# A change to a kernel

A Trainium2 kernel in Tile for eight cores. Each change is traced through the code before it is run; then its result is given, and at the end why.

## The inputs

From the reference program:

~~~python
D_MODEL = 1024
BATCH = 1
SEQ = 2048
DEPTH = 1
GRID_W = 64
D_MIX = D_MODEL
D_ATT = D_MIX // 2
D_HG = D_MIX - D_ATT
ATT_HEADS = 8
ATT_HEAD_DIM = D_ATT // ATT_HEADS
HG_HEADS = 4
HG_HEAD_DIM = D_HG // HG_HEADS
WIN_ROWS_MAX = 8
WIN_COLS = 16
Q_BLOCK_W = 16
K_BLOCK_W = 32
HG_CHUNK = 64
IN_WIDTHS = (D_ATT, D_ATT, D_ATT, D_ATT, D_HG, D_HG, D_HG, D_HG, D_HG)
D_IN = sum(IN_WIDTHS)
LN_EPS = 1e-5
RMS_EPS = 1e-6
DEEPNORM_ALPHA = (2.0 * DEPTH) ** 0.25
DEEPNORM_BETA = (8.0 * DEPTH) ** -0.25
kernel_name = "hymba_natten_hgrn2_deepnorm_encoder"
_first_inputs = setup_float32
_narrow_inputs = setup_float32
~~~

## The kernel

This version passes the check below. Lines that stand in the diff are not repeated here, as marked.

~~~python
import ml_dtypes
import numpy as np
import concourse.bass as bass
from concourse import mybir
from concourse.libnrt import PhysicalAddress, get_dma_mask_from_physical, logical_to_physical_core_id
BF = mybir.dt.bfloat16
F32 = mybir.dt.float32
U16 = mybir.dt.uint16
ACT = mybir.ActivationFunctionType
ALU = mybir.AluOpType
ALPHA = 2.0 ** 0.25
RANKS = [list(range(8))]
POOL = [mybir.EngineType.Pool]
SEG = 389
def input_shard_spec():
    return {"x": (None, ("core_a", "core_b", "hbm"), None)}
def physical(arm, r):
    base = arm.logical - arm.logical % 8
    return logical_to_physical_core_id(base + r, arm.node_id_4, trn_type="TRN2")
def send(cc, arm, r, dst, src, sem):
    phys = physical(arm, r)
    pa = PhysicalAddress.from_phys(phys, node_id=arm.node_id_4)
    cc.remote_dma(dst, src, remote_sem=sem, pid=pa.pnc, routing_id=pa.rid,
                  dma_engine_mask=get_dma_mask_from_physical(int(arm) % 128, phys))
def arrivals(arm, senders):
    return sum(get_dma_mask_from_physical(physical(arm, r), int(arm) % 128).bit_count() for r in senders)
def window_table():
    t = np.full((8, 2, 4, 16, 3, 12, 32), 1e30, np.float32)
    for c in range(8):
        for r in range(4):
            a = 4 * c + r
            row0 = min(max(a - 4, 0), 24)
            for s in range(12):
                if not row0 <= 4 * c - 4 + s < row0 + 8:
                    continue
                for tau, j in enumerate((0, 1, 3)):
                    kc0 = min(max(16 * j - 8, 0), 32)
                    for qc in range(16):
                        col0 = min(max(16 * j + qc - 8, 0), 48)
                        t[c, :, r, qc, tau, s, col0 - kc0:col0 - kc0 + 16] = 0.0
    return t.reshape(8, 128, 3 * 12 * 32).astype(ml_dtypes.bfloat16)
def kernel(tc, ins, outs):
    nc = tc.nc
    x, w_in, w_out = ins["x"][0], ins["w_in"][0], ins["w_out"][0]
    out = outs[0][0]
    pid = nc.sync.partition_id()
    pid_g = nc.gpsimd.partition_id()
    nc.scalar.preload_act_table_set("silu_and_others")
    flip = np.zeros((128, 128), ml_dtypes.bfloat16)
    for p in range(128):
        flip[p, p // 64 * 64 + 63 - p % 64] = 1.0
    flip_d = nc.inline_tensor(flip)
    ident_d = nc.inline_tensor(np.eye(128, dtype=ml_dtypes.bfloat16))
    win_d = nc.inline_tensor(window_table())
    s_i, t_i = np.arange(128)[:, None], np.arange(128)[None, :]
    tri_d = nc.inline_tensor(np.stack([s_i <= t_i, s_i >= t_i], 1).astype(np.uint16))
    vd = nc.dram_tensor("vd", [3, 256, 512], BF)
    rpb_d = nc.dram_tensor("rpb_pad", [4096], BF)
# ... lines 59 to 69 stand in the diff
            D.dma_start(xt[:, i], x[i * 128:(i + 1) * 128, :])
        D.dma_start(ident[:], ident_d[:])
        def load_w(i, src=w_in):
            w_view = src.rearrange("(k p) c -> p k c", p=128)
            t = wp.tile([128, 8, 512], BF, name="w")
# ... lines 75 to 105 stand in the diff
        G.memset(am[:], 0.0)
        ones = tile("ones", [128, 1024])
        G.memset(ones[:], 1.0)
        mean = tile("mean", [128, 128])
        V.memset(mean[:], 1.0 / 128)
# ... lines 111 to 125 stand in the diff
        V.tensor_copy(par[:], pps[:])
        half = tile("half", [128, 36], F32)
        V.tensor_scalar(half[:], par[:, 0:36], 0.5, None, ALU.mult)
        qbias = tile("qbias", [128, 4], F32)
        V.tensor_scalar(qbias[:], par[:, 0:4], -0.125, None, ALU.mult)
        lbt = tile("lbt", [128, 2, 4], F32)
        for d in range(2):
            V.tensor_tensor(lbt[:, d], par[:, 36 + 8 * d:40 + 8 * d], par[:, 40 + 8 * d:44 + 8 * d], ALU.subtract)
        S.activation(lbt[:], lbt[:], ACT.Tanh, scale=0.5)
        c0 = tile("c0", [128, 8], F32)
        c1 = tile("c1", [128, 8], F32)
        c1n = tile("c1n", [128, 8], F32)
        lbf = lbt[:].rearrange("p a b -> p (a b)")
# ... lines 139 to 153 stand in the diff
                for k in range(8):
                    T.matmul(ps[:], lhsT=xT[:, k, i * 128:(i + 1) * 128], rhs=w[:, k, :], start=(k == 0), stop=(k == 7))
                evac(i, ps[:])
        big0 = tile("big0", [128, 2, 2, 1024], F32)
        th = big0[:, 0].rearrange("p d (h t) -> p d h t", h=4)
        lf = big0[:, 1]
        kk = tile("kk", [128, 2, 4, 256])
        big1 = tile("big1", [128, 2, 2050], F32)
        P = big1[:, 0].rearrange("p (d t) -> p d t", d=2)
        xx = big1[:, 1, 0:2048].rearrange("p (d b t) -> p d b t", d=2, b=16)
        Ep = tile("Ep", [128, 2, 1024])
        Em = tile("Em", [128, 2, 1024])
        dd = tile("dd", [128, 2, 32], F32)
        ee = tile("ee", [128, 2, 32], F32)
        gg = tile("gg", [128, 2, 8], F32)
        Fa = tile("Fa", [128, 2, 8, 2], F32)
# ... lines 170 to 200 stand in the diff
            V.tensor_tensor(Fa[:, d, :, 1], e4[:, :, 0], gg[:, d], ALU.mult)
# ... lines 202 to 214 stand in the diff
        for tau in range(3):
            for p in range(4):
# ... lines 217 to 236 stand in the diff
        def load_v(g):
# ... lines 238 to 244 stand in the diff
                left, right = (me - 1) % 8, (me + 1) % 8
                send(cc, arm, left, kT[:, 2], kT[:, 1], sem)
                send(cc, arm, right, kT[:, 0], kT[:, 1], sem)
# ... lines 248 to 302 stand in the diff
        dec = tile("dec", [128, 8], F32)
        V.tensor_tensor(dec[:], RL[:, :, 128], RL[:, :, 129], ALU.add)
        for i in range(7):
# ... lines 306 to 410 stand in the diff
            st = wk.tile([128, 2, 6], F32, name="st")
            for hf in range(2):
                ps = pj.tile([128, 512], F32, name="pj")
                c = slice(hf * 512, hf * 512 + 512)
                T.matmul(ps[:], lhsT=one[:], rhs=bo[:, c], start=True, stop=False)
                for k in range(8):
                    T.matmul(ps[:], lhsT=oT[:, k, i * 128:(i + 1) * 128], rhs=wo[hf][:, k], start=False, stop=(k == 7))
                V.scalar_tensor_tensor(r_[:, c], xt[:, i, c], ALPHA, ps[:], ALU.mult, ALU.add)
                V.bn_stats(st[:, hf], r_[:, c])
            mv = wk.tile([128, 2], F32, name="mv")
            V.bn_aggr(mv[:], st[:].rearrange("p a b -> p (a b)"))
            rstd = wk.tile([128, 1], F32, name="rstd")
            S.activation(rstd[:], mv[:, 1:2], ACT.Ln, bias=eps[:, 1:2])
            S.activation(rstd[:], rstd[:], ACT.Exp, scale=-0.5)
            nb = wk.tile([128, 1], F32, name="nb")
            V.scalar_tensor_tensor(nb[:], mv[:, 0:1], -1.0, rstd[:], ALU.mult, ALU.mult)
            n_ = wk.tile([128, 1024], BF, name="n")
            for hf in range(2):
                c = slice(hf * 512, hf * 512 + 512)
                if hf == 0:
# ... lines 431 to 439 stand in the diff
                    if me != 0:
                        send(cc, arm, 0, recv[i][:, me], recv[i][:, 0], sem)
                    else:
                        cc.wait_entry_barrier(synchronizes=[recv[i][:, 1:8]])
                        cc.wait_inc(sem, arrivals(arm, range(1, 8)), acquire=[recv[i][:, 1:8]])
            with tc.If(pid == 0):
                for r in range(8):
                    D.dma_start(out=out_v[r, i], in_=recv[i][:, r])
~~~

## The check

Each version is built for the chip and then run in the instruction-level simulator with its race detector on. The run must end, and the outputs must be finite and agree with the reference within bounds. A version can fail by a data race, a semaphore race, a deadlock, NaN or inf, wrong values, a read of memory that it has not written, or a refusal by the build. The simulator fills memory that was never written with NaN and refuses most reads of bytes that still belong to an earlier tile. Tile gives a tile its slot at its first write; tiles of one tag take their slots in the order in which the code first writes them, while other ready work may be reordered; a deadlock over slots is found when the kernel is built.

## Change 1, to the kernel above

~~~diff
--- before.py
+++ after.py
@@ -59,11 +59,15 @@
     with tc.sbuf_pool(name="sb", bufs=1) as sb, tc.sbuf_pool(name="wp", bufs=4) as wp, \
             tc.sbuf_pool(name="wk", bufs=2) as wk, \
             tc.psum_pool(name="pj", bufs=2) as pj, tc.psum_pool(name="pa", bufs=2) as pa_, \
-            tc.psum_pool(name="pb", bufs=1) as pb, \
-            tc.manual_schedule(engines={mybir.EngineType.SP}):
+            tc.psum_pool(name="pb", bufs=1) as pb, tc.manual_schedule():
         V, S, G, T, D = nc.vector, nc.scalar, nc.gpsimd, nc.tensor, nc.sync
-        def tile(name, shape, dt=BF, pool=sb):
-            return pool.tile(shape, dt, name=name)
+        def tile(name, shape, dt=BF, tag=None):
+            return sb.tile(shape, dt, name=name, tag=tag or name)
+        def collective(outs):
+            return tc.collective(replica_groups=RANKS, shared_outs=outs, sems=1, alternate_barrier_sems=True)
+        S.dma_start(rpb_d[0:32], ins["rpb"][0].rearrange("a b c -> (a b c)")[0:32])
+        S.dma_start(rpb_d[32:3752], ins["rpb"][0].rearrange("a b c -> (a b c)"))
+        S.dma_start(rpb_d[3752:3816], ins["rpb"][0].rearrange("a b c -> (a b c)")[0:64])
         xt = tile("xt", [128, 2, 1024])
         ident = tile("ident", [128, 128])
         for i in range(2):
@@ -75,31 +79,29 @@
             for h in range(2):
                 D.dma_start(t[:, :, 256 * h:256 * h + 256], w_view[:, :, i * 512 + 256 * h:i * 512 + 256 * h + 256])
             return t
-        w_first = load_w(5)
+        w_zf = load_w(5)
         prow = tile("prow", [56, 128])
         S.dma_start(prow[0:36], ins["b_in"][0].rearrange("(r f) -> r f", f=128))
         S.dma_start(prow[36:44], ins["lb_fwd_logits"].rearrange("l (r f) -> (l r) f", f=128))
         S.dma_start(prow[44:52], ins["lb_bwd_logits"].rearrange("l (r f) -> (l r) f", f=128))
         S.dma_start(prow[52:56], ins["hg_norm_gain"][0].rearrange("(r f) -> r f", f=128))
-        bv = tile("bv", [128, 2, 512])
-        S.dma_start(bv[:, 0], ins["b_in"][0:1, 1024:1536].to_broadcast([128, 512]))
-        S.dma_start(bv[:, 1], ins["b_in"][0:1, 3584:4096].to_broadcast([128, 512]))
-        zero = tile("zero", [1, 64])
-        G.memset(zero[:], 0.0)
-        G.dma_start(rpb_d[0:32].rearrange("(o f) -> o f", o=1), zero[:, 0:32])
-        G.dma_start(rpb_d[3752:3816].rearrange("(o f) -> o f", o=1), zero[:])
-        G.dma_start(rpb_d[32:3752], ins["rpb"][0].rearrange("a b c -> (a b c)"))
-        flips = tile("flips", [128, 128])
-        G.dma_start(flips[:], flip_d[:])
-        segr = sb.tile([128, 4, SEG], BF, name="segr", tag="kbT")
+        segr = tile("segr", [128, 4, SEG], tag="kbT")
         for hh in range(2):
             for r in range(4):
                 src = bass.AP(rpb_d, 32 + hh * 465 + r * 31 - 16, [[1, 16], [930, 4], [1, SEG]])
-                G.dma_start(segr[hh * 64 + r * 16:hh * 64 + r * 16 + 16], src)
+                D.dma_start(segr[hh * 64 + r * 16:hh * 64 + r * 16 + 16], src)
+        flips = tile("flips", [128, 128])
+        G.dma_start(flips[:], flip_d[:])
         win = tile("win", [128, 3, 12, 32])
         G.dma_start(win[:].rearrange("p a b c -> p (a b c)"), win_d[bass.ds(pid_g, 1)].rearrange("o p f -> (o p) f"))
         tri = tile("tri", [128, 2, 128], U16)
         G.dma_start(tri[:], tri_d[:])
+        w_zb = load_w(6)
+        bv = tile("bv", [128, 2, 512])
+        S.dma_start(bv[:, 0], ins["b_in"][0:1, 1024:1536].to_broadcast([128, 512]))
+        S.dma_start(bv[:, 1], ins["b_in"][0:1, 3584:4096].to_broadcast([128, 512]))
+        w_k = load_w(1)
+        w_v = load_w(2)
         qz = tile("qz", [128, 4, 4, 128])
         G.memset(qz[:], 0.0)
         am = tile("am", [128, 2, 4, 2, 128])
@@ -111,15 +113,14 @@
         eps = tile("eps", [128, 2], F32)
         V.memset(eps[:, 0:1], 1e-6)
         V.memset(eps[:, 1:2], 1e-5)
+        one = tile("one", [1, 128])
+        V.memset(one[:], 1.0)
         xT = tile("xT", [128, 8, 256])
         for i in range(2):
             ps = pj.tile([128, 8, 128], BF, name="pj")
             for k in range(8):
                 T.transpose(ps[:, k], xt[:, i, k * 128:(k + 1) * 128], ident[:])
-            if i == 0:
-                V.tensor_copy(xT[:, :, 0:128], ps[:])
-            else:
-                S.copy(xT[:, :, 128:256], ps[:])
+            (S.copy if i else V.tensor_copy)(xT[:, :, 128 * i:128 * i + 128], ps[:])
         pps = pb.tile([128, 56], BF, name="tr", tag="misc")
         T.transpose(pps[:], prow[:], ident[0:56, 0:56])
         par = tile("par", [128, 56], F32)
@@ -139,15 +140,16 @@
         V.tensor_scalar(c0[:], lbf, 0.25, 0.75, ALU.mult, ALU.add)
         V.tensor_scalar(c1[:], lbf, -0.25, 0.25, ALU.mult, ALU.add)
         V.tensor_scalar(c1n[:], lbf, 0.25, -0.25, ALU.mult, ALU.add)
+        def col_pair(w, h, evac):
+            ps = pj.tile([128, 2, 256], F32, name="pj")
+            for c in range(2):
+                col = (2 * h + c) * 128
+                for k in range(8):
+                    T.matmul(ps[:, c], lhsT=w[:, k, col:col + 128], rhs=xT[:, k, :], start=(k == 0), stop=(k == 7))
+                evac(2 * h + c, ps[:, c])
         def proj_T(w, evac):
             for h in range(2):
-                ps = pj.tile([128, 2, 256], F32, name="pj")
-                for c in range(2):
-                    col = (2 * h + c) * 128
-                    for k in range(8):
-                        T.matmul(ps[:, c], lhsT=w[:, k, col:col + 128], rhs=xT[:, k, :], start=(k == 0), stop=(k == 7))
-                for c in range(2):
-                    evac(2 * h + c, ps[:, c])
+                col_pair(w, h, evac)
         def proj_tok(w, evac):
             for i in range(2):
                 ps = pj.tile([128, 512], F32, name="pj")
@@ -170,31 +172,36 @@
         Fb = tile("Fb", [128, 2, 8, 2], F32)
         D2 = tile("D2", [128, 2, 8], F32)
         tot = tile("tot", [128, 8], F32)
+        km = kk[:].rearrange("p d h (b t) -> p d (h b) t", b=2)
+        kx = Em[:].rearrange("p d (b t) -> p d b t", t=128)
+        kb = tile("kb", [128, 2, 8, 128])
+        kl = tile("kl", [128, 2, 4, 128], tag="sd")
         def gate_proj(d, w):
-            proj_T(w, lambda p, ps: S.activation(
-                th[:, d, p], ps, ACT.Tanh, scale=0.5, bias=half[:, 20 + 4 * d + p:21 + 4 * d + p]))
-        def gate_k(d):
-            for p in range(4):
+            def evac(p, ps):
                 hd = 4 * d + p
-                G.tensor_scalar(kk[:, d, p], th[:, d, p], c1n[:, hd:hd + 1], c1[:, hd:hd + 1], ALU.mult, ALU.add)
-        def gates(d):
+                S.activation(th[:, d, p], ps, ACT.Tanh, scale=0.5, bias=half[:, 20 + hd:21 + hd])
+                V.tensor_scalar(kk[:, d, p], th[:, d, p], c1n[:, hd:hd + 1], c1[:, hd:hd + 1], ALU.mult, ALU.add)
+            proj_T(w, evac)
+        def gate_scan(d):
             for p in range(4):
                 hd = 4 * d + p
                 S.activation(lf[:, d, p * 256:(p + 1) * 256], th[:, d, p], ACT.Ln, scale=c1[:, hd:hd + 1], bias=c0[:, hd:hd + 1])
             V.memset(P[:, d, 0:1], 0.0)
             V.tensor_tensor_scan(P[:, d, 1:1025], ones[:], lf[:, d], 0.0, ALU.mult, ALU.add)
+            p32 = P[:, d, 0:1024].rearrange("p (b t) -> p b t", t=32)[:, :, 0]
+            p32n = P[:, d, 1:1025].rearrange("p (b t) -> p b t", t=32)[:, :, 31]
+            V.tensor_tensor(dd[:, d], p32n, p32, ALU.subtract)
             view = P[:, d, 1:1025] if d == 0 else P[:, d, 0:1024]
             ref = P[:, d, 0:1024].rearrange("p (b t) -> p b t", t=64)[:, :, 32:33].to_broadcast([128, 16, 64])
             V.tensor_tensor(xx[:, d], view.rearrange("p (b t) -> p b t", t=64), ref, ALU.subtract)
+        def gate_exp(d):
             xf = xx[:, d].rearrange("p b t -> p (b t)")
+            S.activation(Em[:, d], xf, ACT.Exp, scale=-1.0 if d == 0 else 1.0)
+            S.activation(ee[:, d], dd[:, d], ACT.Exp)
             S.activation(Ep[:, d], xf, ACT.Exp, scale=1.0 if d == 0 else -1.0)
-            S.activation(Em[:, d], xf, ACT.Exp, scale=-1.0 if d == 0 else 1.0)
-            V.tensor_scalar(Ep[:, d], Ep[:, d], 1e17, None, ALU.min)
+        def gate_keys(d):
             V.tensor_scalar(Em[:, d], Em[:, d], 1e17, None, ALU.min)
-            p32 = P[:, d, 0:1024].rearrange("p (b t) -> p b t", t=32)[:, :, 0]
-            p32n = P[:, d, 1:1025].rearrange("p (b t) -> p b t", t=32)[:, :, 31]
-            V.tensor_tensor(dd[:, d], p32n, p32, ALU.subtract)
-            S.activation(ee[:, d], dd[:, d], ACT.Exp)
+            V.tensor_tensor(kk[:, d].rearrange("p h t -> p (h t)"), kk[:, d].rearrange("p h t -> p (h t)"), Em[:, d], ALU.mult)
             e4 = ee[:, d].rearrange("p (b t) -> p b t", t=4)
             V.tensor_tensor(gg[:, d], e4[:, :, 1], e4[:, :, 2], ALU.mult)
             V.tensor_copy(Fa[:, d, :, 0], e4[:, :, 0])
@@ -202,13 +209,22 @@
             V.tensor_copy(Fb[:, d, :, 1], e4[:, :, 3])
             V.tensor_tensor(Fb[:, d, :, 0], e4[:, :, 3], gg[:, d], ALU.mult)
             V.tensor_tensor(D2[:, d], Fa[:, d, :, 1], e4[:, :, 3], ALU.mult)
+            fac = (Fb, Fa)[d][:, d].rearrange("p b c -> p (b c)").unsqueeze(2).to_broadcast([128, 16, 64])
+            V.tensor_tensor(kb[:, d].rearrange("p b (c t) -> p (b c) t", c=2), km[:, d].rearrange("p b (c t) -> p (b c) t", c=2), fac, ALU.mult)
+            V.tensor_tensor(kl[:, d], kb[:, d].rearrange("p (h b) t -> p h b t", b=2)[:, :, d],
+                            D2[:, d].rearrange("p (h b) -> p h b", b=2)[:, :, 1 - d:2 - d].to_broadcast([128, 4, 128]), ALU.mult)
+        def gate_late(d):
             d2 = D2[:, d].rearrange("p (b t) -> p b t", t=2)
             V.tensor_tensor(tot[:, 4 * d:4 * d + 4], d2[:, :, 0], d2[:, :, 1], ALU.mult)
-        gate_proj(0, w_first)
-        gate_k(0)
+            near, far = slice(64 - 64 * d, 128 - 64 * d), slice(64 * d, 64 * d + 64)
+            V.tensor_copy(kx[:, d, :, near], km[:, d, :, near])
+            V.tensor_tensor(kx[:, d, :, far], km[:, d, :, far], gg[:, d].unsqueeze(2).to_broadcast([128, 8, 64]), ALU.mult)
+            V.tensor_scalar(Ep[:, d], Ep[:, d], 1e17, None, ALU.min)
+        gate_proj(0, w_zf)
+        w_qa = load_w(0)
         seg = tile("seg", [128, 4, SEG])
         for p in range(4):
-            ps = pj.tile([128, SEG], F32, name="pj")
+            ps = pa_.tile([128, SEG], F32, name="sc")
             T.matmul(ps[:], lhsT=flips[:], rhs=segr[:, p], start=True, stop=True)
             S.copy(seg[:, p], ps[:])
         bias = tile("bias", [128, 3, 4, 12, 32])
@@ -217,20 +233,17 @@
                 a = seg[:]
                 src = bass.AP(a.tensor, a.offset + p * SEG + 16 - 8 * tau, [list(a.ap[0]), [31, 12], [1, 32]])
                 G.tensor_tensor(bias[:, tau, p], win[:, tau], src, ALU.subtract)
-        gate_proj(1, load_w(6))
-        gate_k(1)
-        sg = tile("sg", [128, 2, 4, 256])
-        last = []
-        proj_T(load_w(8), lambda p, ps: S.activation(sg[:, 1, p], ps, ACT.Silu, bias=par[:, 32 + p:33 + p]))
-        proj_T(load_w(3), lambda p, ps: last.append(S.activation(sg[:, 0, p], ps, ACT.Silu, bias=par[:, 12 + p:13 + p])))
-        with tc.issue_after(last[-1].ins):
-            S.preload_act_table_set("natural_log_exp_and_others")
-            gates(0)
-            gates(1)
+        gate_proj(1, w_zb)
+        w_i = load_w(7)
+        S.preload_act_table_set("natural_log_exp_and_others")
+        gate_scan(0)
+        gate_scan(1)
         kT = tile("kT", [128, 3, 4, 256])
-        proj_T(load_w(1), lambda p, ps: S.activation(kT[:, 1, p], ps, ACT.Identity, bias=par[:, 4 + p:5 + p]))
-        w_v, w_i, w_qh, w_qa = load_w(2), load_w(7), load_w(4), load_w(0)
-        vn = sb.tile([128, 2, 512], BF, name="vn", tag="vn")
+        proj_T(w_k, lambda p, ps: S.activation(kT[:, 1, p], ps, ACT.Identity, bias=par[:, 4 + p:5 + p]))
+        w_qh = load_w(4)
+        gate_exp(0)
+        gate_keys(0)
+        vn = tile("vn", [128, 2, 512])
         proj_tok(w_v, lambda i, ps: V.tensor_tensor(vn[:, i], ps, bv[:, 0], ALU.add))
         VJ = tile("VJ", [128, 3, 4, 512])
         D.dma_start(vd[1].rearrange("(t p) f -> p t f", p=128), vn[:])
@@ -238,7 +251,7 @@
             for j, kc0 in enumerate((0, 8, 24, 32)):
                 D.dma_start(VJ[:, g, j], bass.AP(vd, g * 131072 + kc0 * 512, [[64 * 512, 4], [512, 32], [1, 512]]))
         load_v(1)
-        with tc.collective(replica_groups=RANKS, shared_outs=[kT[:, 0], kT[:, 2], vd[0], vd[2]], sems=1, alternate_barrier_sems=True) as cc:
+        with collective([kT[:, 0], kT[:, 2], vd[0], vd[2]]) as cc:
             (sem,) = cc.sems
             for arm in tc.SwitchCoreId(POOL, n=128):
                 me = arm.logical % 8
@@ -248,55 +261,176 @@
                 send(cc, arm, left, vd[2], vd[1], sem)
                 send(cc, arm, right, vd[0], vd[1], sem)
                 cc.wait_inc(sem, 2 * arrivals(arm, (left, right)), acquire=[kT[:, 0], kT[:, 2], vd[0], vd[2]])
-        ih = tile("ih", [128, 2, 512])
-        proj_tok(w_i, lambda i, ps: V.tensor_tensor(ih[:, i], ps, bv[:, 1], ALU.add))
-        wo = [load_w(i, w_out) for i in range(2)]
-        load_v(0)
-        load_v(2)
-        qh = tile("qh", [128, 4, 256])
-        proj_T(w_qh, lambda p, ps: S.activation(qh[:, p], ps, ACT.Identity, bias=par[:, 16 + p:17 + p]))
+        w_gh = load_w(8)
+        gate_exp(1)
         def evac_q(p, ps):
             for hh in range(2):
                 sl = slice(hh * 64, hh * 64 + 64)
-                o = qz[sl, p, :, sl].rearrange("p j (r c) -> p j r c", r=4)
-                i = ps[sl].rearrange("p (r j c) -> p j r c", r=4, j=4)
-                V.tensor_scalar(o, i, -0.125, qbias[sl, p:p + 1], ALU.mult, ALU.add)
+                S.activation(qz[sl, p, :, sl].rearrange("p j (r c) -> p j r c", r=4),
+                             ps[sl].rearrange("p (r j c) -> p j r c", r=4, j=4), ACT.Identity, scale=-0.125, bias=qbias[sl, p:p + 1])
         proj_T(w_qa, evac_q)
-        km = kk[:].rearrange("p d h (b t) -> p d (h b) t", b=2)
-        kx = Em[:].rearrange("p d (b t) -> p d b t", t=128)
-        kb = tile("kb", [128, 2, 8, 128])
-        kl = sb.tile([128, 2, 4, 128], BF, name="kl", tag="vn")
-        kbT = sb.tile([128, 2, 8, 128], BF, name="kbT", tag="kbT")
+        w_ga = load_w(3)
+        gate_keys(1)
+        load_v(0)
+        load_v(2)
+        ih = tile("ih", [128, 2, 512])
+        proj_tok(w_i, lambda i, ps: V.tensor_tensor(ih[:, i], ps, bv[:, 1], ALU.add))
+        wo = [load_w(0, w_out)]
+        kbT = tile("kbT", [128, 2, 8, 128])
         Ls = tile("Ls", [128, 8, 130])
         for d in range(2):
-            V.tensor_tensor(kk[:, d].rearrange("p h t -> p (h t)"), kk[:, d].rearrange("p h t -> p (h t)"), Em[:, d], ALU.mult)
-            fac = (Fb, Fa)[d][:, d].rearrange("p b c -> p (b c)").unsqueeze(2).to_broadcast([128, 16, 64])
-            V.tensor_tensor(kb[:, d].rearrange("p b (c t) -> p (b c) t", c=2), km[:, d].rearrange("p b (c t) -> p (b c) t", c=2), fac, ALU.mult)
-            near, far = slice(64 - 64 * d, 128 - 64 * d), slice(64 * d, 64 * d + 64)
-            V.tensor_copy(kx[:, d, :, near], km[:, d, :, near])
-            V.tensor_tensor(kx[:, d, :, far], km[:, d, :, far], gg[:, d].unsqueeze(2).to_broadcast([128, 8, 64]), ALU.mult)
-            V.tensor_tensor(kl[:, d], kb[:, d].rearrange("p (h b) t -> p h b t", b=2)[:, :, d],
-                            D2[:, d].rearrange("p (h b) -> p h b", b=2)[:, :, 1 - d:2 - d].to_broadcast([128, 4, 128]), ALU.mult)
             ps = pb.tile([128, 4, 2, 128], BF, name="tr", tag="misc")
             for h in range(4):
                 for b in range(2):
                     T.transpose(ps[:, h, b], kl[:, d, h] if b == d else kb[:, d, 2 * h + b], ident[:])
             S.copy(kbT[:, d], ps[:].rearrange("p h b t -> p (h b) t"))
+        for d in range(2):
             ps = pb.tile([128, 4, 128], F32, name="L", tag="misc")
             for h in range(4):
                 for b in range(2):
                     T.matmul(ps[:, h], lhsT=kbT[:, d, 2 * h + b], rhs=ih[:, b, h * 128:(h + 1) * 128], start=(b == 0), stop=(b == 1))
             S.copy(Ls[:, 4 * d:4 * d + 4, 0:128], ps[:])
+            gate_late(d)
         V.tensor_copy(Ls[:, :, 128], tot[:])
         V.tensor_tensor(Ls[:, :, 129], tot[:], Ls[:, :, 128], ALU.subtract)
         RL = tile("RL", [128, 8, 130])
-        with tc.collective(replica_groups=RANKS, shared_outs=[RL[:]], sems=1, alternate_barrier_sems=True) as cc:
+        with collective([RL[:]]) as cc:
             (sem,) = cc.sems
             for arm in tc.SwitchCoreId(POOL, n=128):
                 me = arm.logical % 8
                 for hd in range(8):
                     send(cc, arm, hd, RL[:, me if hd < 4 else 7 - me], Ls[:, hd], sem)
                 cc.wait_inc(sem, arrivals(arm, range(8)), acquire=[RL[:]])
+        oT = tile("oT", [128, 8, 256])
+        sg = tile("sg", [128, 2, 4, 256])
+        KC0 = (0, 8, 24, 32)
+        att = {}
+        def scores(n):
+            p, j = divmod(n, 4)
+            sc = pa_.tile([128, 12, 32], F32, name="sc")
+            rhs = kT[:, :, p].rearrange("p g (r c) -> p g r c", c=64)[:, :, :, KC0[j]:KC0[j] + 32]
+            T.matmul(sc[:].rearrange("p (g r) c -> p g r c", g=3), lhsT=qz[:, p, j], rhs=rhs, start=True, stop=True)
+            s = wk.tile([128, 384], F32, name="s")
+            mx = wk.tile([128, 1], F32, name="mx", bufs=3)
+            V.tensor_tensor_reduce(s[:], sc[:].rearrange("p a b -> p (a b)"),
+                                   bias[:, (0, 1, 1, 2)[j], p].rearrange("p a b -> p (a b)"),
+                                   1.0, 3e38, ALU.add, ALU.min, mx[:])
+            pr = wk.tile([128, 384], BF, name="pr", bufs=3)
+            sm = wk.tile([128, 1], F32, name="sm", bufs=3)
+            S.activation(pr[:], s[:], ACT.Exp, scale=-1.0, bias=mx[:], accum_out=sm[:])
+            att[n] = (pr, sm)
+        def scale(n):
+            pr, sm = att[n]
+            rs = wk.tile([128, 1], F32, name="rs", bufs=3)
+            V.reciprocal(rs[:], sm[:])
+            dg = wk.tile([128, 128], BF, name="dg", bufs=3)
+            V.tensor_scalar(dg[:], ident[:], rs[:], None, ALU.mult)
+            att[n] = (pr, dg)
+        def flip_p(n):
+            pr, dg = att[n]
+            pt = pa_.tile([128, 3, 128], F32, name="pt")
+            for g in range(3):
+                T.matmul(pt[:, g], lhsT=pr[:, g * 128:(g + 1) * 128], rhs=dg[:], start=True, stop=True)
+            pts = wk.tile([128, 3, 128], BF, name="pts")
+            S.copy(pts[:], pt[:])
+            att[n] = pts
+        def values(n):
+            p, j = divmod(n, 4)
+            pts = att.pop(n)
+            if j == 0:
+                att["pv"] = pb.tile([128, 4, 128], F32, name="pv")
+            pv = att["pv"]
+            for g in range(3):
+                T.matmul(pv[:, j], lhsT=VJ[:, g, j, p * 128:(p + 1) * 128], rhs=pts[:, g], start=(g == 0), stop=(g == 2))
+            if j == 3:
+                for hh in range(2):
+                    sl = slice(hh * 64, hh * 64 + 64)
+                    o = oT[sl, p].rearrange("p (r j c) -> p j r c", r=4, j=4)
+                    g_ = sg[sl, 0, p].rearrange("p (r j c) -> p j r c", r=4, j=4)
+                    V.tensor_tensor(o, pv[sl, :, sl].rearrange("p j (r c) -> p j r c", r=4), g_, ALU.mult)
+        def attend(n):
+            if n < 16:
+                scores(n)
+            if 1 <= n < 17:
+                scale(n - 1)
+            if 2 <= n < 18:
+                flip_p(n - 2)
+            if 3 <= n < 19:
+                values(n - 3)
+        qh = tile("qh", [128, 4, 256])
+        qm = Ep[:].rearrange("p d (b t) -> p d b t", t=128)
+        qb = tile("qb", [128, 2, 8, 128])
+        aoff = tile("aoff", [128, 4, 2, 128], tag="vn")
+        sd = tile("sd", [128, 8, 128])
+        def evac_qh(p, ps):
+            S.activation(qh[:, p], ps, ACT.Identity, bias=par[:, 16 + p:17 + p])
+        def queries(d):
+            V.tensor_tensor(Ep[:, d], qh[:].rearrange("p h t -> p (h t)"), Ep[:, d], ALU.mult)
+            fac = (Fa, Fb)[d][:, d].rearrange("p b c -> p (b c)").unsqueeze(2).to_broadcast([128, 16, 64])
+            V.tensor_tensor(qb[:, d].rearrange("p b (c t) -> p (b c) t", c=2), qm[:, d].rearrange("p b (c t) -> p (b c) t", c=2), fac, ALU.mult)
+        def near_scores(d, hp):
+            ps = pb.tile([128, 4, 128], F32, name="A", tag="misc")
+            for b in range(4):
+                for c in range(2):
+                    t = slice(64 * c, 64 * c + 64)
+                    T.matmul(ps[:, b, t], lhsT=(km if c == d else kx)[:, d, 4 * hp + b], rhs=qm[:, d, 4 * hp + b, t], start=True, stop=True)
+            V.copy_predicated(am[:, d, 2 * hp:2 * hp + 2].rearrange("p a b c -> p (a b) c"), tri[:, d:d + 1].to_broadcast([128, 4, 128]), ps[:])
+        def far_scores(hp):
+            ps = pb.tile([128, 2, 2, 128], F32, name="A", tag="misc")
+            for h2 in range(2):
+                h = 2 * hp + h2
+                for d in range(2):
+                    T.matmul(ps[:, h2, d], lhsT=kb[:, d, 2 * h + d], rhs=qb[:, d, 2 * h + 1 - d], start=True, stop=True)
+            S.copy(aoff[:, 2 * hp:2 * hp + 2], ps[:])
+        def scaled_states(d):
+            for h in range(4):
+                V.tensor_scalar(sd[:, 4 * d + h], SI[:, 4 * d + h], D2[:, d, 2 * h + d:2 * h + d + 1], None, ALU.mult)
+        po = {}
+        def recur_out(hp, part):
+            if part == 0:
+                po[hp] = pj.tile([128, 2, 256], F32, name="pj")
+            for h2 in range(2):
+                h = 2 * hp + h2
+                e = slice(h * 128, h * 128 + 128)
+                for b in range(2):
+                    o = po[hp][:, h2, b * 128:(b + 1) * 128]
+                    T.matmul(o, lhsT=ih[:, b, e], rhs=am[:, 0, h, b], start=True, stop=False)
+                    T.matmul(o, lhsT=ih[:, b, e], rhs=am[:, 1, h, b], start=False, stop=False)
+                    T.matmul(o, lhsT=ih[:, 1 - b, e], rhs=aoff[:, h, 1 - b], start=False, stop=False)
+                    for d in range(2):
+                        st = SI if b == d else sd
+                        T.matmul(o, lhsT=st[:, 4 * d + h], rhs=qb[:, d, 2 * h + b], start=False, stop=(d == 1))
+        rms = {}
+        def recur_norm(hp):
+            sq = wk.tile([128, 512], BF, name="sq")
+            pof = po[hp][:].rearrange("p a b -> p (a b)")
+            S.activation(sq[:], pof, ACT.Square)
+            ms = pb.tile([128, 512], F32, name="ms", tag="misc")
+            T.matmul(ms[:], lhsT=mean[:], rhs=sq[:], start=True, stop=True)
+            ln = wk.tile([128, 512], F32, name="ln")
+            S.activation(ln[:], ms[:], ACT.Ln, bias=eps[:, 0:1])
+            S.activation(ln[:], ln[:], ACT.Exp, scale=-0.5)
+            V.tensor_tensor(ln[:], pof, ln[:], ALU.mult)
+            for h2 in range(2):
+                h = 2 * hp + h2
+                V.scalar_tensor_tensor(oT[:, 4 + h], ln[:, h2 * 256:h2 * 256 + 256], par[:, 52 + h:53 + h], sg[:, 1, h], ALU.mult, ALU.mult)
+        for h in range(2):
+            col_pair(w_qh, h, evac_qh)
+            attend(2 * h)
+            attend(2 * h + 1)
+        wo.append(load_w(1, w_out))
+        lnp = tile("lnp", [128, 2, 1024])
+        for i, nme in enumerate(("ln_gain", "ln_bias")):
+            D.dma_start(lnp[:, i], ins[nme][0:1, :].to_broadcast([128, 1024]))
+        bo = tile("bo", [1, 1024])
+        D.dma_start(bo[:], ins["b_out"][0:1, :])
+        queries(0)
+        queries(1)
+        S.preload_act_table_set("silu_and_others")
+        col_pair(w_gh, 0, lambda p, ps: S.activation(sg[:, 1, p], ps, ACT.Silu, bias=par[:, 32 + p:33 + p]))
+        near_scores(0, 0)
+        col_pair(w_gh, 1, lambda p, ps: S.activation(sg[:, 1, p], ps, ACT.Silu, bias=par[:, 32 + p:33 + p]))
+        near_scores(0, 1)
         ST = tile("ST", [128, 8, 128], F32)
         STb = tile("STb", [128, 8, 128])
         V.memset(ST[:, 0], 0.0)
@@ -306,105 +440,24 @@
             V.scalar_tensor_tensor(ST[:, i + 1], ST[:, i], dec[:, i:i + 1], RL[:, i, 0:128], ALU.mult, ALU.add)
         V.tensor_copy(STb[:], ST[:])
         SI = tile("SI", [128, 8, 128])
-        with tc.collective(replica_groups=RANKS, shared_outs=[SI[:]], sems=1, alternate_barrier_sems=True) as cc:
+        with collective([SI[:]]) as cc:
             (sem,) = cc.sems
             for arm in tc.SwitchCoreId(POOL, n=128):
                 me = arm.logical % 8
                 for r in range(8):
                     send(cc, arm, r, SI[:, me], STb[:, r if me < 4 else 7 - r], sem)
                 cc.wait_inc(sem, arrivals(arm, range(8)), acquire=[SI[:]])
-        oT = tile("oT", [128, 8, 256])
-        for p in range(4):
-            pv = pb.tile([128, 4, 128], F32, name="pv")
-            for j, kc0 in enumerate((0, 8, 24, 32)):
-                sc = pa_.tile([128, 12, 32], F32, name="sc")
-                rhs = kT[:, :, p].rearrange("p g (r c) -> p g r c", c=64)[:, :, :, kc0:kc0 + 32]
-                T.matmul(sc[:].rearrange("p (g r) c -> p g r c", g=3), lhsT=qz[:, p, j], rhs=rhs, start=True, stop=True)
-                s = wk.tile([128, 384], F32, name="s")
-                mx = wk.tile([128, 1], F32, name="mx")
-                V.tensor_tensor_reduce(s[:], sc[:].rearrange("p a b -> p (a b)"),
-                                       bias[:, (0, 1, 1, 2)[j], p].rearrange("p a b -> p (a b)"),
-                                       1.0, 3e38, ALU.add, ALU.min, mx[:])
-                pr = wk.tile([128, 384], BF, name="pr")
-                sm = wk.tile([128, 1], F32, name="sm")
-                S.activation(pr[:], s[:], ACT.Exp, scale=-1.0, bias=mx[:], accum_out=sm[:])
-                rs = wk.tile([128, 1], F32, name="rs")
-                V.reciprocal(rs[:], sm[:])
-                dg = wk.tile([128, 128], BF, name="dg")
-                V.tensor_scalar(dg[:], ident[:], rs[:], None, ALU.mult)
-                pt = pa_.tile([128, 3, 128], F32, name="pt")
-                for g in range(3):
-                    T.matmul(pt[:, g], lhsT=pr[:, g * 128:(g + 1) * 128], rhs=dg[:], start=True, stop=True)
-                pts = wk.tile([128, 3, 128], BF, name="pts")
-                S.copy(pts[:], pt[:])
-                for g in range(3):
-                    T.matmul(pv[:, j], lhsT=VJ[:, g, j, p * 128:(p + 1) * 128], rhs=pts[:, g], start=(g == 0), stop=(g == 2))
-            for hh in range(2):
-                sl = slice(hh * 64, hh * 64 + 64)
-                o = oT[sl, p].rearrange("p (r j c) -> p j r c", r=4, j=4)
-                g_ = sg[sl, 0, p].rearrange("p (r j c) -> p j r c", r=4, j=4)
-                V.tensor_tensor(o, pv[sl, :, sl].rearrange("p j (r c) -> p j r c", r=4), g_, ALU.mult)
-        qm = Ep[:].rearrange("p d (b t) -> p d b t", t=128)
-        qb = tile("qb", [128, 2, 8, 128])
-        aoff = tile("aoff", [128, 4, 2, 128])
-        sd = tile("sd", [128, 8, 128])
-        for d in range(2):
-            V.tensor_tensor(Ep[:, d], qh[:].rearrange("p h t -> p (h t)"), Ep[:, d], ALU.mult)
-            fac = (Fa, Fb)[d][:, d].rearrange("p b c -> p (b c)").unsqueeze(2).to_broadcast([128, 16, 64])
-            V.tensor_tensor(qb[:, d].rearrange("p b (c t) -> p (b c) t", c=2), qm[:, d].rearrange("p b (c t) -> p (b c) t", c=2), fac, ALU.mult)
-        for d in range(2):
-            for hp in range(2):
-                ps = pa_.tile([128, 4, 128], F32, name="sc")
-                for b in range(4):
-                    for c in range(2):
-                        t = slice(64 * c, 64 * c + 64)
-                        T.matmul(ps[:, b, t], lhsT=(km if c == d else kx)[:, d, 4 * hp + b], rhs=qm[:, d, 4 * hp + b, t], start=True, stop=True)
-                V.copy_predicated(am[:, d, 2 * hp:2 * hp + 2].rearrange("p a b c -> p (a b) c"), tri[:, d:d + 1].to_broadcast([128, 4, 128]), ps[:])
-        for hp in range(2):
-            ps = pa_.tile([128, 2, 2, 128], F32, name="sc")
-            for h2 in range(2):
-                h = 2 * hp + h2
-                for d in range(2):
-                    T.matmul(ps[:, h2, d], lhsT=kb[:, d, 2 * h + d], rhs=qb[:, d, 2 * h + 1 - d], start=True, stop=True)
-            S.copy(aoff[:, 2 * hp:2 * hp + 2], ps[:])
-        for h in range(4):
-            for d in range(2):
-                V.tensor_scalar(sd[:, 4 * d + h], SI[:, 4 * d + h], D2[:, d, 2 * h + d:2 * h + d + 1], None, ALU.mult)
-        for hp in range(2):
-            po = pj.tile([128, 2, 256], F32, name="pj")
-            for h2 in range(2):
-                h = 2 * hp + h2
-                e = slice(h * 128, h * 128 + 128)
-                for b in range(2):
-                    o = po[:, h2, b * 128:(b + 1) * 128]
-                    T.matmul(o, lhsT=ih[:, b, e], rhs=am[:, 0, h, b], start=True, stop=False)
-                    T.matmul(o, lhsT=ih[:, b, e], rhs=am[:, 1, h, b], start=False, stop=False)
-                    T.matmul(o, lhsT=ih[:, 1 - b, e], rhs=aoff[:, h, 1 - b], start=False, stop=False)
-                    for d in range(2):
-                        st = SI if b == d else sd
-                        T.matmul(o, lhsT=st[:, 4 * d + h], rhs=qb[:, d, 2 * h + b], start=False, stop=(d == 1))
-            sq = wk.tile([128, 512], BF, name="sq")
-            pof = po[:].rearrange("p a b -> p (a b)")
-            S.activation(sq[:], pof, ACT.Square)
-            ms = pa_.tile([128, 512], F32, name="sc")
-            T.matmul(ms[:], lhsT=mean[:], rhs=sq[:], start=True, stop=True)
-            ln = wk.tile([128, 512], F32, name="ln")
-            S.activation(ln[:], ms[:], ACT.Ln, bias=eps[:, 0:1])
-            rr = ln
-            S.activation(rr[:], ln[:], ACT.Exp, scale=-0.5)
-            V.tensor_tensor(rr[:], pof, rr[:], ALU.mult)
-            on = rr[:].rearrange("p (a b) -> p a b", a=2)
-            for h2 in range(2):
-                h = 2 * hp + h2
-                V.scalar_tensor_tensor(oT[:, 4 + h], on[:, h2], par[:, 52 + h:53 + h], sg[:, 1, h], ALU.mult, ALU.mult)
-        lnp = tile("lnp", [128, 2, 1024])
-        for i, n in enumerate(("ln_gain", "ln_bias")):
-            S.dma_start(lnp[:, i], ins[n][0:1, :].to_broadcast([128, 1024]))
-        bo = tile("bo", [1, 1024])
-        S.dma_start(bo[:], ins["b_out"][0:1, :])
-        one = tile("one", [1, 128])
-        V.memset(one[:], 1.0)
-        recv = [sb.tile([128, 8, 1024], BF, name=f"recv{i}", tag=f"big{i}") for i in range(2)]
+        col_pair(w_ga, 0, lambda p, ps: S.activation(sg[:, 0, p], ps, ACT.Silu, bias=par[:, 12 + p:13 + p]))
+        near_scores(1, 0)
+        col_pair(w_ga, 1, lambda p, ps: S.activation(sg[:, 0, p], ps, ACT.Silu, bias=par[:, 12 + p:13 + p]))
+        near_scores(1, 1)
+        S.preload_act_table_set("natural_log_exp_and_others")
+        extra = {5: lambda: far_scores(0), 6: lambda: far_scores(1), 8: lambda: scaled_states(0), 9: lambda: scaled_states(1),
+                 11: lambda: recur_out(0, 0), 13: lambda: recur_norm(0), 14: lambda: recur_out(1, 0), 16: lambda: recur_norm(1)}
+        for n in range(4, 19):
+            attend(n)
+            extra.get(n, lambda: None)()
+        recv = [tile(f"recv{i}", [128, 8, 1024], tag=f"big{i}") for i in range(2)]
         out_v = out.rearrange("(r i p) c -> r i p c", i=2, p=128)
         for i in range(2):
             r_ = wk.tile([128, 1024], F32, name="r")
@@ -431,9 +484,11 @@
                     S.activation(n_[:, c], r_[:, c], ACT.Identity, scale=rstd[:], bias=nb[:])
                 else:
                     V.tensor_scalar(n_[:, c], r_[:, c], rstd[:], nb[:], ALU.mult, ALU.add)
+            for hf in range(2):
+                c = slice(hf * 512, hf * 512 + 512)
                 V.tensor_tensor(n_[:, c], n_[:, c], lnp[:, 0, c], ALU.mult)
                 V.tensor_tensor(recv[i][:, 0, c], n_[:, c], lnp[:, 1, c], ALU.add)
-            with tc.collective(replica_groups=RANKS, shared_outs=[recv[i][:, 1:8]], sems=1, alternate_barrier_sems=True) as cc:
+            with collective([recv[i][:, 1:8]]) as cc:
                 (sem,) = cc.sems
                 for arm in tc.SwitchCoreId(POOL, n=128):
                     me = arm.logical % 8
~~~

### Trace

1. The hunks, in order.
   - Hunk 1: `tc.manual_schedule()` replaces `engines={SP}`; `tile` gains `tag`; there is a `collective` helper; the `rpb_d` pads are now filled from `rpb` on S.
   - Hunk 2: load order in `wp` (4 slots); `segr` moves to D; `zero` goes away.
   - Hunks 3 to 5: `one` moves earlier, `col_pair` evacuates each half at once, and the gates split into `gate_scan`, `gate_exp`, `gate_keys`, `gate_late`. `kl` takes tag `sd`.
   - Hunks 6 and 7: `seg` goes through `sc`; projections are reordered; `evac_q` moves to S.
   - Hunks 8 and 9: attention becomes a pipeline (`attend`) with `bufs=3` on `mx`, `pr`, `sm`, `rs`, `dg`; `aoff` takes tag `vn`; `near_scores`, `far_scores` and `ms` use `misc`. The collectives keep their order.
   - Hunk 10: the final norm loop is split in two.

2. Padding. `rpb` has 8·15·31 = 3720 elements: 465 per head, 930 per head pair. The three S writes cover 0:32, 32:3752 and 3752:3816. The `segr` read with the highest address has hh=1, r=3: start 32+465+93-16 = 574, plus 15 + 3·930 + 388 = 3767, below 3816. The lowest is 16. All read bytes are written. Could a nonzero pad matter? A pad value reaches `bias` only where `window_table` leaves 1e30, so 1e30 minus a small finite number still masks. Harmless.

3. `segr` is read on D from bytes that S DMAs write. The Trainium skill says DMAs are ordered only by a completion wait. Tile tracks the accesses and emits that wait, as it must already for the `vd[1]` write and `load_v(1)`. S cannot cast in a DMA; `prow` already takes `b_in` into bf16 on S, but the dtype of `rpb` itself is not printed. This leaves a small residue.

4. Slots of `w`. The first four are w_zf, w_zb, w_k, w_v.
   - `w_qa` is loaded after `gate_proj(0, w_zf)` and `w_i` after `gate_proj(1, w_zb)`.
   - `w_qh` comes after `proj_T(w_k, ...)` and `w_gh` after `proj_tok(w_v, ...)`.
   - `w_ga` comes after `proj_T(w_qa, evac_q)`, `wo[0]` after `proj_tok(w_i, ...)`, `wo[1]` after both `col_pair(w_qh, ...)`.
   
   At the end w_gh, w_ga and the two `wo` are live, exactly four. Every slot's last reader stands earlier in the program than the next writer, so in-order engines cannot cycle here.

5. D queue. `load_v(0)` waits for the first collective. Ahead of it stand w_gh and w_ga, neither of which needs the halo. Behind it stands `wo[0]`, needed only at the end. Is anything before the collective waiting for a later D entry? The collective needs `kT[:, 1]` and `vd[1]`, whose loads are earlier. This closes.

6. PSUM banks: pj 2, sc 2, pt 2, misc 1, pv 1, total 8. Largest tiles are 2048 bytes. With `misc` at one slot, the order is pps, tr, tr, L, L, four near, two far, two ms; each is copied out before the next is written. `po[0]` is written at n=11 and last read at n=13, `po[1]` at 14 and 16; two `pj` slots suffice, and no other `pj` tile is first written between them.

7. `col_pair`: group c=1 opens with start=True in the bank of c=0. It clears written-bits for the whole bank, but group 0 has stopped by then and data is not cleared. The S read of `ps[:, 0]` beside T's c=1 writes would be a bank collision by the Trainium skill's PSUM page; both are in one tile, and Tile serializes same-bank pairs of different engines within a tensor. Same reasoning for `pv` across j.

8. Attention pipeline.
   - First trips: attend(0) runs scores(0); attend(1) scores(1), scale(0); attend(2) scores(2), scale(1), flip_p(0); attend(3) adds values(0).
   - `pr(n)` is written at n and last read at n+2; scores(n+3) takes its slot afterwards, so three are enough. `dg` lives from n+1 to n+2.
   - `pts(n)` lives from n+2 to n+3; flip_p(n+2) at n+4 reuses its slot, so two suffice.
   - Middle trip n=6: values(3) has j=3 and reads `sg[:, 0, 0]`, written by `col_pair(w_ga, 0, ...)` before attend(4). values(4) at n=7 opens a new `pv` after those reads.
   - Last: attend(18) runs values(15), finishing `oT[:, 0:4]`.

9. Gates. `gate_scan` fills `dd` and `xx`; `gate_exp` reads them for Em, ee, Ep; `gate_keys` clamps Em, multiplies `kk`, forms gg, Fa, Fb, D2, then kb and kl. `fac` uses Fb for d=0 and Fa for d=1, both written just above. `kx` aliases Em: is Em overwritten before its last use? `gate_late(d)` stands after `gate_keys(d)`, whose `kk` product is the last use. Ep is clamped in `gate_late`, before `queries`. The order holds.

10. Shared tags. `kl` (2048 bytes) is last read by the transposes; `sd` is first written at n=8. `vn` is last read by the `vd[1]` DMA; `aoff` is first written at n=5. `segr` is done when `seg` is made; `kbT` comes later. `recv` reuses big0 and big1 after the gates. All close.

11. Late inputs. `am` is written by four `near_scores` before n=4, `aoff` at 5 and 6, `sd` at 8 and 9 from SI, all before `recur_out(0, 0)` at 11. `qb` comes from `queries`, after both qh pairs. `sg[:, 1]` is written before `recur_norm(0)`.

12. Activation tables. Tanh runs under the silu set; Ln and Exp of the gates and Exp of attend(0..3) under the natural-log set. The two w_gh and two w_ga pairs stand between `preload_act_table_set("silu_and_others")` and the next natural-log preload, with no Exp or Ln between. S is now kept in program order, so the sets match.

13. Operands. `evac_q` on S computes -0.125·ps + qbias with partitions 0 or 64 alike in all three operands; this equals the old formula. `kk` moves from G to V, SBUF to SBUF. G never touches PSUM.

14. Space. Summing the tiles gives roughly 204 KiB of about 208, so the difference is added up in bytes: aoff -2048, zero -128, pr +768, dg +256, mx, sm, rs +32 each after padding. The net is -1056 bytes against a kernel that fits.

15. Collectives. Five in the same order on Pool, with the same `sems=1, alternate_barrier_sems=True`. Between them Pool has no new work, and send sources (`kT[:, 1]`, `vd[1]`, `Ls`, `STb`, `recv[i][:, 0]`) are not rewritten afterwards. RL and SI are fresh tiles on every core, so early remote writes meet no local reader.

16. Forecast: a pass. The riskiest new access is the reuse of single-slot tags under in-order engines, above all `misc` and the `w` slots; it is closed by each last reader standing ahead of the next writer, as with `wo.append(load_w(1, w_out))` after both qh pairs. What remains is the builder's handling of full manual scheduling around the core switches.

Verdict before the run: it passes the check (chance of passing: 83 in 100).

### Result

The version passed the check.

## Why change 1 passed

A near version deadlocked:

~~~text
concourse.bass_interp.DeadlockException: Deadlock detected!
Tile pj_1098 (needed by I-1099, InstMatmult from kernel.py::148) is waiting for a slot of tag 'pj' (without tag= or offset=, a tile's tag is its name) of pool 'pj' (bufs=2); all of that tag's slots are held by pj_421, pj_431.
Tile vn_420 (needed by I-430, InstTensorTensor from kernel.py::247) is waiting for a slot of tag 'vn' (without tag= or offset=, a tile's tag is its name) of pool 'sb' (bufs=1); all of that tag's slots are held by kl_231.
If the tiles on a line above must be live at the same time, raise bufs= for their tag or give some of them another tag.
[cut]
~~~

From that version to this one:

~~~diff
--- before.py
+++ after.py
@@ -176,5 +176,5 @@
         kx = Em[:].rearrange("p d (b t) -> p d b t", t=128)
         kb = tile("kb", [128, 2, 8, 128])
-        kl = tile("kl", [128, 2, 4, 128], tag="vn")
+        kl = tile("kl", [128, 2, 4, 128], tag="sd")
         def gate_proj(d, w):
             def evac(p, ps):
@@ -361,5 +361,5 @@
         qm = Ep[:].rearrange("p d (b t) -> p d b t", t=128)
         qb = tile("qb", [128, 2, 8, 128])
-        aoff = tile("aoff", [128, 4, 2, 128])
+        aoff = tile("aoff", [128, 4, 2, 128], tag="vn")
         sd = tile("sd", [128, 8, 128])
         def evac_qh(p, ps):
~~~

The weak place is the moved key work. `gate_keys(0)` now writes `kl` before `proj_tok(w_v, ...)` first writes `vn`; in the earlier kernel `kl` shared tag `vn` but was written after it.

The check states the rule: a tile gets its slot at its first write, in code order for a tag. The message adds `bufs=1`.

The near version kept `tag="vn"` on `kl`, so `kl_231` took the slot and `vn_420` waited, at I-430, the V add that evacuates `proj_tok`. `pj_421` and `pj_431` are likely the two `proj_tok` tiles, held until those adds run. `pj_1098` needs one of their slots at I-1099, the matmul in `col_pair`, likely the `w_qa` projection. The transposes that release `kl` stand later on the tensor engine, and `gate_keys(1)`, which writes the other half of `kl`, stands later on V. With engines in code order under `tc.manual_schedule()`, the cycle closes. It was found in Tile's slot assignment, so nothing reached a chip.

Here `kl = tile("kl", [128, 2, 4, 128], tag="sd")` pairs it with `sd`, first written by `scaled_states(0)` after `attend(8)`, long after the transposes. `aoff` takes the `vn` slot, first written by `far_scores(0)`, after the `vd[1]` DMA has read `vn`.

The trace in hindsight. The forecast was right. Step 10 decided it: it puts the last reads of `kl` and `vn` before the first writes of `sd` and `aoff`, though it does not mention that `kl` now precedes `vn`.

Step 1 is false: "Hunk 10: the final norm loop is split in two". The diff has eleven hunks; that split is in hunk 11, `evac_q` moves in hunk 9, not in "Hunks 6 and 7", and `gate_late` is in hunk 6, not in "Hunks 3 to 5".

Step 16 is false in "single-slot tags ... above all `misc` and the `w` slots": `wp` has `bufs=4`, and the near run points at `vn`.

The pass settles step 3's doubt about S loading `rpb` and step 16's about manual scheduling around the core switches. The 32-byte padding in step 14 and S order in step 12 rested on builder behaviour not printed.

To carry over. When a change moves a tile's first write ahead of that of another tile sharing its single-slot tag, check that nothing that must run to release the first stands, directly or through another wait, behind the second's write on in-order engines.
